# A change to a kernel

A Trainium2 kernel in raw Bass. Each change is traced through the code before it is run; then its result is given, and at the end why.

## The inputs

From the reference program:

~~~python
D_MODEL = 1024
BATCH = 1
SEQ = 256
DEPTH = 2
CHUNK = 64
Q_BLOCK = 128
MLA_HEADS = 8
MLA_Q_LORA = 384
MLA_KV_LORA = 256
MLA_NOPE_DIM = 64
MLA_ROPE_DIM = 32
MLA_V_DIM = 64
ROPE_THETA = 10000.0
SWA_Q_HEADS = 8
SWA_KV_HEADS = 2
SWA_HEAD_DIM = 64
SWA_WINDOW = 128
SWA_WINDOW_CHUNKS = SWA_WINDOW // CHUNK
DENSE_FF = 2816
N_EXPERTS = 8
TOP_K = 2
EXPERT_FF = 3584
N_DENSE = (DEPTH + 1) // 2
N_MOE = DEPTH // 2
N_BRANCHES = 2
RMS_EPS = 1e-6
NEG_INF = -1e30
IN_SIZES = (
    MLA_Q_LORA,
    MLA_KV_LORA,
    MLA_ROPE_DIM,
    SWA_Q_HEADS * SWA_HEAD_DIM,
    SWA_KV_HEADS * SWA_HEAD_DIM,
    SWA_KV_HEADS * SWA_HEAD_DIM,
    N_BRANCHES * D_MODEL,
)
IN_COLS = sum(IN_SIZES)
IN_OFFSETS = [int(v) for v in np.cumsum(IN_SIZES)[:-1]]
kernel_name = "hybrid_mla_swa_sink_moe_streaming"
_drawn_inputs = setup_inputs
def setup_inputs(seed: int = 0) -> dict:
    key = jax.random.key(seed)
    ks = jax.random.split(key, 32)
    f32 = jnp.float32
    def nrm(k, shape, fan_in):
        return jax.random.normal(k, shape, f32) * (fan_in ** -0.5)
    def gain(k, shape):
        return 1.0 + 0.1 * jax.random.normal(k, shape, f32)
    return {
        "x": jax.random.normal(ks[0], (BATCH, SEQ, D_MODEL), f32),
        "g_attn_norm": gain(ks[1], (DEPTH, D_MODEL)),
        "w_in": nrm(ks[2], (DEPTH, D_MODEL, IN_COLS), D_MODEL),
        "b_gate": 0.1 * jax.random.normal(ks[3], (DEPTH, N_BRANCHES * D_MODEL), f32),
        "g_q_norm": gain(ks[4], (DEPTH, MLA_Q_LORA)),
        "w_q_up": nrm(ks[5], (DEPTH, MLA_Q_LORA, MLA_HEADS * (MLA_NOPE_DIM + MLA_ROPE_DIM)), MLA_Q_LORA),
        "g_kv_norm": gain(ks[6], (DEPTH, MLA_KV_LORA)),
        "w_kv_up": nrm(ks[7], (DEPTH, MLA_KV_LORA, MLA_HEADS * (MLA_NOPE_DIM + MLA_V_DIM)), MLA_KV_LORA),
        "sinks": jax.random.normal(ks[8], (DEPTH, SWA_Q_HEADS), f32),
        "w_br_mla": nrm(ks[9], (DEPTH, MLA_HEADS * MLA_V_DIM, D_MODEL), MLA_HEADS * MLA_V_DIM),
        "w_br_swa": nrm(ks[10], (DEPTH, SWA_Q_HEADS * SWA_HEAD_DIM, D_MODEL), SWA_Q_HEADS * SWA_HEAD_DIM),
        "w_out": nrm(ks[11], (DEPTH, D_MODEL, D_MODEL), D_MODEL),
        "g_ffn_norm": gain(ks[12], (DEPTH, D_MODEL)),
        "dense_w_gate": nrm(ks[13], (N_DENSE, D_MODEL, DENSE_FF), D_MODEL),
        "dense_w_up": nrm(ks[14], (N_DENSE, D_MODEL, DENSE_FF), D_MODEL),
        "dense_w_down": nrm(ks[15], (N_DENSE, DENSE_FF, D_MODEL), DENSE_FF),
        "w_router": nrm(ks[16], (N_MOE, D_MODEL, N_EXPERTS), D_MODEL),
        "moe_w_gate": nrm(ks[17], (N_MOE, N_EXPERTS, D_MODEL, EXPERT_FF), D_MODEL),
        "moe_w_up": nrm(ks[18], (N_MOE, N_EXPERTS, D_MODEL, EXPERT_FF), D_MODEL),
        "moe_w_down": nrm(ks[19], (N_MOE, N_EXPERTS, EXPERT_FF, D_MODEL), EXPERT_FF),
        "g_final": gain(ks[20], (D_MODEL,)),
    }
def setup_inputs(seed=0):
    import zlib
    import numpy as np
    out = dict(_drawn_inputs(seed))
    spreads = {}
    factors = {'g_q_norm': 3.485, 'sinks': 2.873}
    for name, (base, spread) in spreads.items():
        noise = np.random.default_rng([zlib.crc32(name.encode()), seed]).standard_normal(out[name].shape)
        drawn = base * np.exp(spread * noise) if base else spread * noise
        out[name] = __import__('jax').numpy.asarray(drawn.astype(out[name].dtype))
    for name, factor in factors.items():
        out[name] = (out[name] * factor).astype(out[name].dtype)
    return out
~~~

## The kernel

This version passes the check below. Parts that the changes do not touch are left out, as marked.

~~~python
from contextlib import ExitStack
import concourse.bass as bass
from concourse import mybir
F32 = mybir.dt.float32
F32R = mybir.dt.float32r
I32 = mybir.dt.int32
ALU = mybir.AluOpType
ACT = mybir.ActivationFunctionType
AX = mybir.AxisListType.X
P = 128
D = 1024
SEQ = 256
NB = SEQ // P
KD = D // P
DEPTH = 2
# ... lines 16 to 19 left out
HALF = ROPE // 2
# ... lines 21 to 24 left out
NE = 8
# ... lines 26 to 37 left out
UNIT = 2048
HALVED = 2
R = 6
S = 3
N = 512
# ... lines 43 to 46 left out
EG = EFF // N
EU = 6 * EG
# ... lines 49 to 51 left out
K_SIN = K_COS + NB * HALF
K_DIST = K_SIN + NB * HALF
K_IDENT = K_DIST + SEQ
K_BEFORE = K_IDENT + P
K_IOTA = K_BEFORE + P
K_LOWER = K_IOTA + SEQ
K_KEY = K_LOWER + NE * NE
K_ALL = K_KEY + NE
SMALL = P // 2
QUARTER = P // 4
WIDE = 3 * QUARTER
SMALL_AT = (0, 2, 5, 7)
# ... lines 64 to 73 stand in the diff
for kind in range(2):
    for b in range(NB):
# ... lines 76 to 80 left out
LAST = [max(f for f, x in enumerate(FILLS) if x[:2] == (kind, b)) for kind in range(2) for b in range(NB)]
MLA_FILLS = sum(x[0] == 0 for x in FILLS)
EXPS = [sum(len(x[2]) for x in FILLS[:f + 1]) for f in range(NF)]
AUG = QK + NB
# ... lines 85 to 91 stand in the diff
        units.append((w[k0 * P:(k0 + kt) * P, c0:c0 + n].rearrange("(k p) n -> p k n", p=P), kt, n))
    for l in range(DEPTH):
# ... lines 94 to 130 left out
    UM = len(units)
    assert UM == at[1, "ffn"]
    with ExitStack() as ctx:
        used = [(nc.sbuf_base + 31) // 32 * 32]
        def place(name, shape, dt, offset=None):
            size = 4
            for s in shape[1:]:
                size *= s
            if offset is None:
                offset = used[0]
                used[0] += (size + 31) // 32 * 32
            assert offset + size <= nc.sbuf_usable_end, (name, offset + size)
            return nc.alloc_sbuf_tensor_at(name, shape, dt, offset=offset)
        def sem(name):
            return ctx.enter_context(nc.semaphore(name))
        o_raw = used[0]
        raw = place("raw", [P, R, UNIT], F32)
        o_w = used[0]
        parts = place("parts", [P, S, 2, UNIT], F32R)
        whi, wlo = parts[:, :, 0, :], parts[:, :, 1, :]
        xs = place("xs", [P, NB, D], F32)
# ... lines 152 to 159 left out
        o_o = used[0]
# ... lines 161 to 182 left out
        gout = place("gout", [P, NB, D], F32, o_xn)
        gfin = place("gfin", [P, D], F32, o_g + 8192)
        xT = place("xT", [P, KD + KD * SEQ], F32, o_g)
        xf = place("xf", [P, 2, NB, 4, P], F32, o_o)
# ... lines 187 to 193 stand in the diff
        av_again = place("av_again", [P, 2, N], F32, o_qT + 4096)
        o_own = used[0]
        place("own_pair", [P, 2, UNIT], F32)
        pairs = [place(f"pair{i}", [P, 2, UNIT], F32, o) for i, o in enumerate(
            [o_raw + 8 * UNIT * i for i in range(R // 2)] + [o_o + 8192, o_qT, o_h, o_g] + [o_w + 8 * UNIT * i for i in range(S)]
            + [o_own])]
# ... lines 200 to 205 stand in the diff
        o_pT = used[0]
        pT = place("pT", [P, 2, N], F32)
        halves = place("halves", [P, 2, N], F32, o_pT)
        o_cst = used[0]
# ... lines 210 to 229 left out
        rank = place("rank", [P, NB, NE], F32, o_sx + 1088)
# ... lines 231 to 233 left out
        psum8 = place("psum8", [P, NB], F32, o_sx + 1312)
        comb = place("comb", [P, NB, NE], F32, o_sx + 1344)
        pos = place("pos", [P, NB, NE], F32, o_sx + 1408)
        most = place("most", [P, 1], F32, o_sx + 1472)
# ... lines 238 to 256 stand in the diff
        past = place("past", [P, NB, AGAIN, NE], F32, o_sx + 3744)
        comb_again = place("comb_again", [P, NB, AGAIN, NE], F32, o_sx + 3872)
        o_pick = used[0]
# ... lines 260 to 265 stand in the diff
        TB = T + DN
        ident = cst[:, K_IDENT:K_IDENT + P]
        before = cst[:, K_BEFORE:K_BEFORE + P]
        LOW, QK_PAIR, H_PAIR, G_PAIR, W_PAIR = (R // 2 + i for i in range(5))
        OWN_PAIR = W_PAIR + S
        raw_landed = [sem(f"raw_landed{i}") for i in range(R)]
        pair_landed = raw_landed[::2] + [sem(f"pair_landed{i}") for i in range(LOW, len(pairs))]
        EARLY_PAIRS = [LOW, QK_PAIR, H_PAIR] + list(range(W_PAIR, W_PAIR + S))
        hi_done = sem("hi_done")
        lo_done = sem("lo_done")
        unit_used = sem("unit_used")
        const_landed = pair_landed[LOW]
        gain_landed = sem("gain_landed")
        last_landed = sem("last_landed")
        LAST_UNIT = UM + NE * EU - 1
        x_landed = sem("x_landed")
        turned_landed = pair_landed[W_PAIR:W_PAIR + 3]
        first_landed = pair_landed[QK_PAIR:QK_PAIR + HALVED]
        first_hi, first_lo = sem("first_hi"), sem("first_lo")
        sink_landed = sem("sink_landed")
# ... lines 286 to 316 left out
        x_added = layered("x_added")
        silu_done, ff_ready = layered("silu_done"), layered("ff_ready")
        ff_T, ff_hi, ff_lo = layered("ff_T"), layered("ff_hi"), layered("ff_lo")
        down_done = sem("down_done")
        slots_turned = sem("slots_turned")
        wr_gained, half_out = sem("wr_gained"), sem("half_out")
        turned_out = sem("turned_out")
        logits_done = sem("logits_done")
        mask_ready, counted = sem("mask_ready"), sem("counted")
        lmax_ready, lexp_done = sem("lmax_ready"), sem("lexp_done")
        routed, selected, comb_ready = sem("routed"), sem("selected"), sem("comb_ready")
        picked, gathered = sem("picked"), sem("gathered")
# ... lines 329 to 346 stand in the diff
        FIRST_PAIRS = [OWN_PAIR, 1, H_PAIR, 2, QK_PAIR, LOW, G_PAIR, FREED_W[0], 0] + FREED_W[1:]
        LAST_ROUND = len(FIRST_PAIRS)
        PAIRS = NE * EU // 2
# ... lines 350 to 355 left out
        def place_loads():
            order = list(FIRST_PAIRS)
            held = {}
# ... lines 359 to 366 stand in the diff
                placed[g] = (pair, held.get(pair), loads[pair])
                held[pair] = g
            return placed, loads, held[G_PAIR]
        PLACED, LOADS, LAST_IN_G = place_loads()
# ... lines 371 to 426 left out
        def side_by_side(o, even, odd, w_even, w_odd, start, stop):
            nc.tensor.matmul(o[:SMALL], even, w_even, start=start, stop=stop)
            return nc.tensor.matmul(o[SMALL:], odd, w_odd, start=start, stop=stop)
        def quarter(o, at, tokens, w, start, stop):
            return nc.tensor.matmul(o[at * QUARTER:(at + 1) * QUARTER], tokens, w, start=start, stop=stop,
                                    tile_position=(0, at * QUARTER))
# ... lines 433 to 444 left out
        OUT = [DN, A[2:]]
        COUNTS = [A[2]] + DN
        def is_small(e):
            return e in SMALL_AT
# ... lines 449 to 457 stand in the diff
            return T[b] if j < DG else A[2 + b]
        def down_order(j):
            if j < DG:
                return [(b, h, [DN, T][b][h]) for b in range(NB) for h in range(2)]
# ... lines 462 to 464 left out
        def _(sp):
# ... lines 466 to 471 left out
            def load(u, src, kt, n, e=None):
                if u >= UM:
                    sp.wait_ge(lo_done, u - R + 1 - NE * EU + times(e, EU))
# ... lines 475 to 478 left out
            def load_pair(g, src):
                pair, held, _ = PLACED[g]
# ... lines 481 to 576 left out
        def _(act):
            own = [0]
            def done(ins):
                own[0] += 1
                ins.then_inc(act_own, 1)
                return own[0]
# ... lines 583 to 811 left out
            def tokens_high(i, n, e, bank):
                act.wait_ge(gathered, 2 * n + i + 1 + e * 2)
                for kk in range(4):
                    k = 4 * i + kk
                    c = G_LAYER + G_FFN + k
                    nc.scalar.activation(heTh[:, k, :], bank[:, kk * P:(kk + 1) * P], ACT.Copy, scale=gcol[:, c:c + 1]
                                         ).then_inc(he_hi, 1)
            def small_sums(e, j, u):
                act.wait_ge(unit_used, u + (2 if e < NE - 1 else 3))
                nc.scalar.activation(halves[:SMALL, 0, :], A[j % 2][SMALL:, :], ACT.Copy).then_inc(small_out, 1)
                act.wait_ge(folded, EG * e + j + 1)
                nc.scalar.activation(one_sg[:SMALL], one_sg[:SMALL], ACT.Silu).then_inc(silu_done[1], 1)
                act.wait_ge(unit_used, u + 4)
                if j:
                    act.wait_ge(ff_ready[1], EG * e + j)
                nc.scalar.activation(halves[:SMALL, 1, :], A[2 + j % 2][SMALL:, :], ACT.Copy).then_inc(small_out, 1)
            def wide_sums(e, j, u):
                gate, up = A[j % 2], A[2 + j % 2]
                act.wait_ge(unit_used, u + 3)
                nc.scalar.activation(pT[QUARTER:2 * QUARTER, 0, :], gate[3 * QUARTER:, :], ACT.Copy).then_inc(wide_out, 1)
                act.wait_ge(unit_used, u + 4)
                if e or j:
                    act.wait_ge(ff_ready[1], EG * e + j)
                nc.scalar.activation(pT[2 * QUARTER:WIDE, 1, :], up[:QUARTER, :], ACT.Copy).then_inc(wide_out, 1)
                act.wait_ge(folded, EG * e + j + 1)
                nc.scalar.activation(one_sg[:WIDE], one_sg[:WIDE], ACT.Silu).then_inc(silu_done[1], 1)
# ... lines 838 to 882 stand in the diff
                for j in range(EG + 1):
                    u = base + group_at(j)
                    ahead.to(u + (5 if j < EG else 2))
                    if j:
                        act.wait_ge(ff_T[1], j + e * EG)
                        nc.scalar.activation(aTh[:, (j - 1) % 2], turned_bank(j)[:].rearrange("p (k t) -> p k t", k=4),
                                             ACT.Copy).then_inc(ff_hi[1], 1)
                    if j == EG:
                        ahead.to(u + 3)
                    if j < EG:
                        act.wait_ge(unit_used, u + 2 + e * EU)
                        if j >= 2:
                            act.wait_ge(ff_ready[1], EG * n + j - 1 + e * EG)
                        nc.scalar.activation(sg_again[:, j % 2, :], A[j % 2][:], ACT.Silu).then_inc(silu_done[1], 1)
                    if j == 1:
                        act.wait_ge(cw_T, e + 2)
                        nc.scalar.activation(cwT[:], T[1][:, :SEQ], ACT.Copy).then_inc(cw_out, 1)
                ahead.to(base + EU)
                act.wait_ge(unit_used, base + EU + e * EU)
# ... lines 902 to 945 left out
        def _(dve):
            own = [0]
            def done(ins):
                own[0] += 1
                ins.then_inc(dve_own, 1)
                return own[0]
            def settle():
                dve.wait_ge(dve_own, own[0])
# ... lines 954 to 1260 left out
            nc.vector.sem_inc(lmax_ready, 1)
            done(nc.vector.tensor_tensor(outdone[:], key[:].unsqueeze(1).broadcast_to([P, NE, NE]),
                                         key[:].unsqueeze(2).broadcast_to([P, NE, NE]), ALU.is_gt))
            settle()
# ... lines 1265 to 1284 stand in the diff
            settle()
            done(nc.vector.tensor_scalar(flag[:], most[:], 0.5, None, ALU.is_gt))
            settle()
            nc.vector.sem_inc(routed, 1)
            settle()
            nc.vector.tensor_copy(expert_at[:], order[:]).then_inc(routed, 1)
            def combine():
# ... lines 1292 to 1298 left out
                nc.vector.tensor_tensor(comb[:], pe8[:], psum8[:].unsqueeze(2).broadcast_to([P, NB, NE]), ALU.mult
                                        ).then_inc(comb_ready, 1)
            def pick_next(e):
# ... lines 1302 to 1313 stand in the diff
            def choose(col, chosen_before):
                nc.vector.tensor_copy(posc[:], past[:].rearrange("p b r e -> p b (r e)")[:, :, bass.ds(col, 1)].rearrange(
                    "p b a -> p (b a)")).then_inc(selected, 1)
                dve.wait_ge(selected, chosen_before + 1)
                for b in range(NB):
                    nc.vector.tensor_scalar(pick[:, b], cst[:, K_IOTA:K_IOTA + P],
                                            posc[:, b:b + 1], None, ALU.is_equal).then_inc(picked, 1)
# ... lines 1321 to 1330 left out
            def weigh_last():
# ... lines 1332 to 1335 left out
                nc.vector.tensor_reduce(posc[:], last_pos[:], AX, ALU.add).then_inc(selected, 1)
                nc.vector.tensor_reduce(combc[:], last_comb[:], AX, ALU.add).then_inc(selected, 1)
                dve.wait_ge(selected, 2)
                slots = cst[:, K_IOTA:K_IOTA + SMALL].unsqueeze(1).broadcast_to([P, 2, SMALL])
                for b in range(NB):
# ... lines 1341 to 1352 stand in the diff
                    k = 4 * i + kk
                    c = G_LAYER + G_FFN + k
                    nc.vector.scalar_tensor_tensor(
                        heTl[:, k, :], bank[:, kk * P:(kk + 1) * P], gcol[:, c:c + 1],
                        heTh[:, k, :].bitcast(F32), ALU.mult, ALU.subtract).then_inc(he_lo, 1)
            def add_spread(b, banks, full, value, added):
                for h in range(2):
                    dve.wait_ge(full, value + h)
                    c = xs[:, b, h * N:(h + 1) * N]
                    nc.vector.tensor_tensor(c, banks[h][:], c, ALU.add).then_inc(added, 1)
            def turn_gated(e, j):
                settle()
                dve.wait_ge(ff_ready[1], EG * e + j + 1)
                for i in range(slots_of(e) // QUARTER):
                    slots = slice(i * QUARTER, (i + 1) * QUARTER)
# ... lines 1368 to 1371 left out
            def small_gated(e, j):
                gate, up = A[j % 2], A[2 + j % 2]
# ... lines 1374 to 1382 left out
                nc.vector.tensor_tensor(one_av[:SMALL], one_av[:SMALL], one_sg[:SMALL], ALU.mult
                                        ).then_inc(ff_ready[1], 1)
                turn_gated(e, j)
            def wide_gated(e, j):
                gate, up = A[j % 2], A[2 + j % 2]
                third = slice(2 * QUARTER, WIDE)
                dve.wait_ge(wide_out, wide_copies(e, j, 1))
                nc.vector.tensor_tensor(one_sg[:WIDE], gate[:WIDE, :], pT[:WIDE, 0, :], ALU.add).then_inc(folded, 1)
                dve.wait_ge(wide_out, wide_copies(e, j, 2))
# ... lines 1392 to 1394 left out
                dve.wait_ge(wide_out, wide_copies(e, j, 4))
                dve.wait_ge(slots_turned, EG * e + j)
                nc.vector.tensor_tensor(one_av[:WIDE], pT[:WIDE, 1, :], one_sg[:WIDE], ALU.mult
                                        ).then_inc(ff_ready[1], 1)
                turn_gated(e, j)
            def expert(e):
# ... lines 1401 to 1437 stand in the diff
                for j in range(EG + 1):
                    u = base + group_at(j)
# ... lines 1440 to 1446 left out
                    if j < EG:
                        ahead.to(u + (7 if j < EG - 1 else 6))
                        dve.wait_ge(unit_used, u + 4 + e * EU)
                        dve.wait_ge(silu_done[1], EG * n + j + 1 + e * EG)
                        nc.vector.tensor_tensor(av_again[:, j % 2], A[2 + j % 2][:], sg_again[:, j % 2], ALU.mult
                                                ).then_inc(ff_ready[1], 1)
                ahead.to(base + EU)
                dve.wait_ge(unit_used, base + EU + e * EU)
                nc.vector.tensor_copy(oe[:, N:], DN[1][:]).then_inc(oe_dve, 1)
# ... lines 1456 to 1507 left out
        def _(pe):
# ... lines 1509 to 1551 left out
            for l in range(DEPTH):
# ... lines 1553 to 1679 left out
                def values(f):
# ... lines 1681 to 1866 left out
            def small_products(e, u, h, bank, border):
                w = there(e, u)
                for kk in range(0, 4, 2):
                    k = 4 * h + kk
                    if border:
                        pe.wait_ge(he_hi, 8 * e + k + 2)
# ... lines 1873 to 1875 left out
            def small_down(e, u, j, i, q):
                w = there(e, u)
                for h in range(2):
                    last = side_by_side(DN[h], aTf[:, q, 2 * i, :SMALL], aTf[:, q, 2 * i + 1, :SMALL],
                                        w[:, h * N:(h + 1) * N], w[:, D + h * N:D + (h + 1) * N],
                                        j == 1 and i == 0, j == EG and i == 1)
                    if u == LAST_UNIT and h == 0:
                        last.then_inc(half_out, 1)
                last.then_inc(unit_used, 1)
            def hold_residual():
                pe.wait_ge(x_added[1], X_AGAIN)
                for i, bank in HELD.items():
                    b, h = i // 2, i % 2
                    nc.tensor.matmul(bank[:], ident, xs[:, b, h * N:(h + 1) * N], start=True, stop=False)
            def last_spread():
                for b in range(NB):
# ... lines 1892 to 1900 stand in the diff
                def product(o, at, kk, group, w, first, last):
                    return quarter(o, at, heTf[:, 4 * h + kk, group * QUARTER:(group + 1) * QUARTER],
# ... lines 1903 to 1949 left out
            def turn_weights(count):
                pe.wait_ge(weighed, NB * count)
                for b in range(NB):
# ... lines 1953 to 1964 stand in the diff
                    if j < EG:
                        if j >= 2:
                            pe.wait_ge(silu_done[1], EG * e + j - 1)
                        for h in range(2):
# ... lines 1969 to 1974 stand in the diff
                        for h in range(2):
                            small_products(e, u + 1 + 2 * h, h, A[2 + j % 2], False)
# ... lines 1977 to 1980 left out
            def last_expert(e):
                for j in range(EG + 1):
                    u = UM + e * EU + group_at(j)
                    if j < EG:
                        if j >= 2:
                            pe.wait_ge(silu_done[1], EG * e + j - 1)
# ... lines 1987 to 1993 stand in the diff
                    if j < EG:
# ... lines 1995 to 1998 left out
            def wide_expert(e):
                for j in range(EG + 1):
                    u = UM + e * EU + group_at(j)
                    if j < EG:
                        if j >= 2:
                            pe.wait_ge(silu_done[1], EG * e + j - 1)
                            pe.wait_ge(ff_ready[1], EG * e + j - 1)
                        if j == 0:
                            pe.wait_ge(he_hi, 8 * e + 4)
# ... lines 2008 to 2013 stand in the diff
                        wide_pair(e, u + 2, 1, A[j % 2], A[2 + j % 2])
# ... lines 2015 to 2018 left out
            def expert_again(base, n, e):
# ... lines 2020 to 2028 left out
                def turn_again(j):
                    q = (j - 1) % 2
                    pe.wait_ge(ff_ready[1], EG * n + j + e * EG)
# ... lines 2032 to 2081 left out
            with pe.If(more > 0):
                pe.wait_ge(last_added, 2 * NB)
# ... lines 2084 to 2091 stand in the diff
        @block.gpsimd
        def _(pool):
            pool.wait_ge(x_landed, 16)
            for src, dst in enumerate((qT, kT)):
                pool.dma_start(dst[QK:AUG], mask_rows[:, src:src + 1, :].broadcast_to([NB, HEADS, SEQ])
                               ).then_inc(rows_landed, 16)
# ... lines 2098 to 2139 stand in the diff
_INS = ["x", "w_in", "b_gate", "w_q_up", "w_kv_up", "sinks", "w_br_mla", "w_br_swa", "w_out", "dense_w_gate",
        "dense_w_up", "dense_w_down", "w_router", "moe_w_in", "moe_w_down", "g_final"]
# ... lines 2142 to 2151 left out
    both = np.stack([w[0].reshape(NE, 2, 4, P, EG, N).transpose(0, 4, 1, 3, 2, 5) for w in (gate, up)], axis=4)
# ... lines 2153 to 2181 left out
def kernel(**inputs):
# ... lines 2183 to 2186 left out
    arrays, args = {}, []
    laid = {"moe_w_in": pairs_of_columns(np.asarray(inputs["moe_w_gate"]), np.asarray(inputs["moe_w_up"])),
            "moe_w_down": pairs_of_rows(np.asarray(inputs["moe_w_down"]))}
    for name in _INS:
        a = laid[name] if name in laid else np.ascontiguousarray(np.asarray(inputs[name]))
        arrays[f"in_{name}"] = a
        args.append(nc.dram_tensor(f"in_{name}", a.shape, F32, kind="ExternalInput").ap())
    arrays["in_x_turned"] = turned_input(inputs["x"], inputs["g_attn_norm"])
    args.append(nc.dram_tensor("in_x_turned", (P, KD + KD * SEQ), F32, kind="ExternalInput").ap())
    arrays["in_gain_columns"] = columns_of_gains(*(inputs[f"g_{n}_norm"] for n in ("attn", "q", "kv", "ffn")))
    args.append(nc.dram_tensor("in_gain_columns", (P, DEPTH * G_LAYER), F32, kind="ExternalInput").ap())
    arrays["shape_constants"] = shape_constants()
    args.append(nc.dram_tensor("shape_constants", (P, K_ALL), F32, kind="ExternalInput").ap())
# ... lines 2200 to 2206 stand in the diff
~~~

## The check

Each version is built for the chip and then run in the instruction-level simulator with its race detector on. The run must end, and the outputs must be finite and agree with the reference within bounds. A version can fail by a data race, a semaphore race, a deadlock, NaN or inf, wrong values, a read of memory that it has not written, or a refusal by the build. The simulator fills memory that was never written with NaN and refuses most reads of bytes that still belong to an earlier tile.

## Change 1, to the kernel above

~~~diff
--- before.py
+++ after.py
@@ -64,10 +64,7 @@
 RANK_AT = (7, 0, 4, 1, 2, 5, 3, 6)
 LAST_RANK = RANK_AT[NE - 1]
 AGAIN = 2
-SHIFT = (NE - len(SMALL_AT)) * (WIDE - SMALL)
-ROWS = (NE - 1) * SMALL + SHIFT
-def first_row(rank):
-    return min(rank * WIDE, rank * SMALL + SHIFT, LAST_RANK * SMALL + SHIFT)
+GROUPS_IN = ((0, 1, 2, 1), (2, 1, 2, 0))
 G_LAYER = KD + KQ + KKV + KD
 G_ATTN, G_Q, G_KV, G_FFN = 0, KD, KD + KQ, KD + KQ + KKV
 FILLS = []
@@ -85,7 +82,7 @@
 QT_FILLS = 8
 def trunk(nc, x, w_in, b_gate, w_q_up, w_kv_up, sinks, w_br_mla, w_br_swa, w_out, dense_w_gate, dense_w_up,
           dense_w_down, w_router, moe_w_in, moe_w_down, g_final, x_turned, gain_columns, consts,
-          mask_rows, out, rows_out):
+          mask_rows, out):
     units = []
     at = {}
     def rows(w, k0, kt, c0, n):
@@ -187,7 +184,6 @@
         squares = place("squares", [P, N], F32, o_pj + 8192)[:]
         o_qT = used[0]
         qT = place("qT", [P, HEADS, SEQ], F32)
-        back = [place(f"back{b}", [P, 2, D], F32, o) for b, o in enumerate((o_w, o_w + 4 * UNIT))]
         o_kT = used[0]
         kT = place("kT", [P, HEADS, SEQ], F32)
         sg_again = place("sg_again", [P, 2, N], F32, o_qT)
@@ -200,6 +196,8 @@
         o_bg = used[0]
         bg = place("bg", [P, 2, N], F32)
         oe = place("oe", [P, D], F32, o_bg)
+        oe_high = place("oe_high", [P, N], F32R, o_bg)
+        oe_low = place("oe_low", [P, N], F32R, o_bg + 4 * N)
         o_sx = used[0]
         sx = place("sx", [P, 2, N], F32)
         rt = place("rt", [P, 4, NB * HEADS * HALF], F32, o_sx)
@@ -238,19 +236,15 @@
         flag = place("flag", [P, 1], I32, o_sx + 1504)
         posc = place("posc", [P, NB], F32, o_sx + 1536)
         combc = place("combc", [P, NB], F32, o_sx + 1568)
-        fit, row, turn_pos, row_out, kept, kept_comb, chosen, part = (
-            place(f"slot_{n}", [P, NB, NE], F32, o_sx + 2048 + 64 * i) for i, n in enumerate(
-                ("fit", "row", "turn_pos", "row_out", "kept", "kept_comb", "chosen", "part")))
-        row_sum = place("row_sum", [P, NB], F32, o_sx + 2560)
-        back_w = place("back_w", [P, 2, NB], F32, o_sx + 2592)
+        turn_pos, turn_comb = (place(f"turn_{n}", [P, NB, NE], F32, o_sx + 2048 + 64 * i) for i, n in enumerate(("pos", "comb")))
+        comb_at = place("comb_at", [P, NE, NB], F32, o_sx + 2176)
         next_pos = place("next_pos", [P, NB], F32, o_sx + 2624)
         is_next = place("is_next", [P, NE], F32, o_sx + 2688)
-        slot_out = place("slot_out", [P, 2, NB], I32, o_sx + 2656)
         outdone = place("outdone", [P, NE, NE], F32, o_sx + 2720)
         taken = place("taken", [P, NE, NE], F32, o_sx + 2976)
-        key, place_of, small, rank_row, room, is_last, not_last, excess, order, small_row = (
+        key, place_of, small, room, is_last, excess, order = (
             place(f"turn_{n}", [P, NE], F32, o_sx + 3232 + 32 * i) for i, n in enumerate(
-                ("key", "place", "small", "row", "room", "is_last", "not_last", "excess", "order", "small_row")))
+                ("key", "place", "small", "room", "is_last", "excess", "order")))
         expert_at = place("expert_at", [P, NE], I32, o_sx + 3584)
         last_pos = place("last_pos", [P, NB, NE], F32, o_sx + 3616)
         last_comb = place("last_comb", [P, NB, NE], F32, o_sx + 3680)
@@ -260,6 +254,8 @@
         pick = place("pick", [P, NB, P], F32)
         wrg = place("wrg", [P, KD * NE + P - NE], F32, o_pick)
         cw = place("cw", [P, NB, P], F32, o_cst + 4 * K_DIST)
+        slots_of_tokens = [place("slots_of_tokens0", [P, SEQ], F32R, o_o + 7168),
+                           place("slots_of_tokens1", [P, SEQ], F32R, o_cst + 4 * K_DIST)]
         A = [ctx.enter_context(nc.psum_tensor(f"A{i}", [P, N], F32)) for i in range(4)]
         T = [ctx.enter_context(nc.psum_tensor(f"T{i}", [P, N], F32)) for i in range(2)]
         DN = [ctx.enter_context(nc.psum_tensor(f"DN{i}", [P, N], F32)) for i in range(2)]
@@ -329,18 +325,17 @@
         he_hi, he_lo = sem("he_hi"), sem("he_lo")
         cw_T, cw_out = sem("cw_T"), sem("cw_out")
         weighed = sem("weighed")
-        rows_landed_out, weights_known, back_landed = sem("rows_out"), sem("weights_known"), sem("back_landed")
-        pool_own = sem("pool_own")
+        picks_turned, picks_out = sem("picks_turned"), sem("picks_out")
+        oe_hi, oe_lo, spread_full = sem("oe_hi"), sem("oe_lo"), sem("spread_full")
         small_out, wide_out, folded = sem("small_out"), sem("wide_out"), sem("folded")
         oe_full, oe_act, oe_dve = sem("oe_full"), sem("oe_act"), sem("oe_dve")
         last_full, last_added, last_squared = sem("last_full"), sem("last_added"), sem("last_squared")
         X_DENSE = 4 + 4 * DG
-        X_AGAIN = 4 + 2 * NB
+        X_AGAIN = 4 + 2 * NB * (NE - 1)
         def times(e, per):
             return 0 if e is None else e * per
         def in_main(u):
             return UM <= u < UM + NE * EU
-        BACK_PAIR = W_PAIR
         FREED_W = [W_PAIR + u % S for u in range(UM - S, UM)]
         LATE = 6
         OWN_AT = at[1, "gate"]
@@ -359,8 +354,7 @@
             loads = [sum(raw_slot(u) == s for u in range(UM)) for s in range(0, R, 2)] + [int(p in EARLY_PAIRS) for p in range(LOW, len(pairs))]
             placed = {}
             for g in range(PAIRS):
-                pair = next(i for i in order if (g < PAIRS - EU // 2 or i != BACK_PAIR)
-                            and (g < PAIRS - LAST_ROUND or i != G_PAIR))
+                pair = next(i for i in order if g < PAIRS - LAST_ROUND or i != G_PAIR)
                 order.remove(pair)
                 order.append(pair)
                 loads[pair] += 1
@@ -449,9 +443,9 @@
         def slots_of(e):
             return SMALL if is_small(e) else WIDE
         def copies(e, j, up=0):
-            return (2 * EG + 1) * SMALL_AT.index(e) + 2 * j + up + 1
+            return 2 * EG * SMALL_AT.index(e) + 2 * j + up + 1
         def wide_copies(e, j, i):
-            return (4 * EG + 3) * (e - sum(s < e for s in SMALL_AT)) + 4 * j + i
+            return 4 * EG * (e - sum(s < e for s in SMALL_AT)) + 4 * j + i
         def turned_bank(j):
             return T[1] if j == EG else T[(j - 1) % 2]
         def turned(j, b):
@@ -838,45 +832,37 @@
                 nc.scalar.activation(pT[:QUARTER, 1, :], up[3 * QUARTER:, :], ACT.Copy).then_inc(wide_out, 1)
                 nc.scalar.activation(pT[QUARTER:2 * QUARTER, 1, :], up[QUARTER:2 * QUARTER, :], ACT.Copy
                                      ).then_inc(wide_out, 1)
+            def output_high(e, h):
+                act.wait_ge(unit_used, UM + (e + 1) * EU)
+                act.wait_ge(spread_full, 4 * e + 2 * h)
+                nc.scalar.activation(oe_high[:], DN[h][:], ACT.Copy).then_inc(oe_hi, 1)
             def expert(e):
                 following = e < NE - 1
                 for j in range(EG + 1):
                     u = UM + e * EU + group_at(j)
                     if e and j == 0:
-                        act.wait_ge(oe_act, e)
-                        act.wait_ge(oe_dve, e)
-                        r, w = first_row(RANK_AT[e - 1]), slots_of(e - 1)
-                        act.dma_start(rows_out[r:r + w, :], oe[:w, :]).then_inc(rows_landed_out, 16)
+                        output_high(e - 1, 1)
                     if j < EG and is_small(e):
                         small_sums(e, j, u)
                     elif j < EG:
                         wide_sums(e, j, u)
-                    if e == NE - 1 and j == 1:
+                    if following and j == 3:
+                        act.wait_ge(picks_turned, e + 1)
+                        act.wait_ge(spread_full, 4 * e)
+                        for v in range(1 if is_small(e) else 2):
+                            nc.scalar.activation(slots_of_tokens[v][:], T[1][:, v * SEQ:(v + 1) * SEQ], ACT.Copy
+                                                 ).then_inc(picks_out, 1)
+                    if e == NE - 1 and j == 3:
                         act.wait_ge(cw_T, 1)
                         nc.scalar.activation(cwT[:], T[1][:, :SEQ], ACT.Copy).then_inc(cw_out, 1)
                     if following and j >= EG - 1:
                         tokens_in(j - EG + 1, e + 1, T[j - EG + 1])
-                if e:
-                    act.wait_ge(rows_landed_out, 16 * e)
-                if e == NE - 1:
+                if following:
+                    output_high(e, 0)
+                else:
                     nc.scalar.activation(st[:, 14:15], eps[:], ACT.Sqrt)
                     act.wait_ge(half_out, 2)
                     nc.scalar.activation(oe[:, 0:N], DN[0][:], ACT.Copy).then_inc(oe_act, 1)
-                    return
-                act.wait_ge(unit_used, UM + (e + 1) * EU)
-                if is_small(e):
-                    if e:
-                        act.wait_ge(oe_dve, e)
-                    nc.scalar.activation(halves[:SMALL, 0, :], DN[0][SMALL:, :], ACT.Copy).then_inc(small_out, 1)
-                    nc.scalar.activation(halves[:SMALL, 1, :], DN[1][SMALL:, :], ACT.Copy).then_inc(oe_act, 1)
-                else:
-                    act.wait_ge(ff_ready[1], EG * (e + 1))
-                    nc.scalar.activation(pT[QUARTER:2 * QUARTER, 0, :], DN[0][3 * QUARTER:, :], ACT.Copy
-                                         ).then_inc(wide_out, 1)
-                    nc.scalar.activation(pT[2 * QUARTER:WIDE, 1, :], DN[1][:QUARTER, :], ACT.Copy).then_inc(wide_out, 1)
-                    nc.scalar.activation(oe[:QUARTER, N:], DN[1][3 * QUARTER:, :], ACT.Copy).then_inc(wide_out, 1)
-                    nc.scalar.activation(oe[QUARTER:2 * QUARTER, N:], DN[1][QUARTER:2 * QUARTER, :], ACT.Copy
-                                         ).then_inc(oe_act, 1)
             def expert_again(base, n, e):
                 ahead = Lead(act, split_hi, base, base + EU, e)
                 ahead.next += S
@@ -1265,20 +1251,14 @@
             done(nc.vector.tensor_reduce(place_of[:], outdone[:], AX, ALU.add))
             settle()
             done(nc.vector.tensor_scalar(small[:], place_of[:], NE - len(SMALL_AT) - 0.5, None, ALU.is_gt))
-            done(nc.vector.tensor_scalar(small_row[:], place_of[:], float(SMALL), float(SHIFT), ALU.mult, ALU.add))
             settle()
             done(nc.vector.tensor_tensor(taken[:], place_of[:].unsqueeze(1).broadcast_to([P, NE, NE]),
                                          ranks.unsqueeze(2).broadcast_to([P, NE, NE]), ALU.is_equal))
-            done(nc.vector.scalar_tensor_tensor(rank_row[:], place_of[:], float(WIDE), small_row[:], ALU.mult, ALU.min))
             done(nc.vector.tensor_scalar(is_last[:], place_of[:], float(LAST_RANK), None, ALU.is_equal))
-            done(nc.vector.tensor_scalar(not_last[:], place_of[:], float(LAST_RANK), None, ALU.not_equal))
             done(nc.vector.tensor_scalar(room[:], small[:], float(SMALL - WIDE), float(WIDE), ALU.mult, ALU.add))
             settle()
             done(nc.vector.tensor_tensor(taken[:], taken[:], ranks.unsqueeze(1).broadcast_to([P, NE, NE]), ALU.mult))
             done(nc.vector.tensor_tensor(excess[:], counts, room[:], ALU.subtract))
-            done(nc.vector.tensor_tensor(fit[:], pos[:], room[:].unsqueeze(1).broadcast_to([P, NB, NE]), ALU.is_lt))
-            done(nc.vector.scalar_tensor_tensor(row[:], rank_row[:].unsqueeze(1).broadcast_to([P, NB, NE]),
-                                               float(first_row(LAST_RANK)), pos[:], ALU.min, ALU.add))
             settle()
             done(nc.vector.tensor_reduce(most[:], excess[:], AX, ALU.max))
             done(nc.vector.tensor_reduce(order[:], taken[:], AX, ALU.add))
@@ -1302,12 +1282,16 @@
                 r, w = RANK_AT[e], slots_of(e)
                 done(nc.vector.tensor_scalar(is_next[:], place_of[:], float(r), None, ALU.is_equal))
                 settle()
-                done(nc.vector.tensor_tensor(turn_pos[:], pos[:], is_next[:].unsqueeze(1).broadcast_to([P, NB, NE]),
-                                             ALU.mult))
+                chosen = is_next[:].unsqueeze(1).broadcast_to([P, NB, NE])
+                dve.wait_ge(comb_ready, 1)
+                done(nc.vector.tensor_tensor(turn_pos[:], pos[:], chosen, ALU.mult))
+                done(nc.vector.tensor_tensor(turn_comb[:], comb[:], chosen, ALU.mult))
                 settle()
                 done(nc.vector.tensor_reduce(next_pos[:], turn_pos[:], AX, ALU.add))
+                done(nc.vector.tensor_reduce(comb_at[:, e], turn_comb[:], AX, ALU.add))
                 settle()
                 dve.wait_ge(gathered, 2 * e)
+                dve.wait_ge(picks_turned, e)
                 for b in range(NB):
                     nc.vector.tensor_scalar(pick[:, b, :w], cst[:, K_IOTA:K_IOTA + w], next_pos[:, b:b + 1], None,
                                             ALU.is_equal).then_inc(picked, 1)
@@ -1341,12 +1325,16 @@
                     nc.vector.tensor_scalar(cw[:, b].rearrange("p (r s) -> p r s", r=2), slots,
                                             posc[:, b:b + 1], combc[:, b:b + 1], ALU.is_equal, ALU.mult
                                             ).then_inc(weighed, 1)
-            def add_back(b, r):
-                dve.wait_ge(back_landed, 16 * 2 * NB)
-                dve.wait_ge(weights_known, 1)
-                dve.wait_ge(x_added[1], 4 + 2 * b + r)
-                nc.vector.scalar_tensor_tensor(xs[:, b, :], back[b][:, r, :], back_w[:, r, b:b + 1], xs[:, b, :],
-                                               ALU.mult, ALU.add).then_inc(x_added[1], 1)
+            def output_low(e, h):
+                dve.wait_ge(oe_hi, 2 * e + h + 1)
+                nc.vector.tensor_tensor(oe_low[:], DN[h][:], oe_high[:].bitcast(F32), ALU.subtract).then_inc(oe_lo, 1)
+            def add_outputs(e, h):
+                for b in range(NB):
+                    c = xs[:, b, h * N:(h + 1) * N]
+                    weight = comb_at[:, e, b:b + 1] if e else comb[:, b, 0:1]
+                    dve.wait_ge(spread_full, 4 * e + 2 * h + b + 1)
+                    dve.wait_ge(x_added[1], 4 + 4 * e)
+                    nc.vector.scalar_tensor_tensor(c, T[b][:], weight, c, ALU.mult, ALU.add).then_inc(x_added[1], 1)
             def tokens_low(i, n, e, bank):
                 dve.wait_ge(he_hi, 8 * n + 4 * i + 4 + e * 8)
                 for kk in range(4):
@@ -1401,37 +1389,28 @@
                 for j in range(EG + 1):
                     if e == 0 and j == 0:
                         combine()
-                    if e == NE - 2 and j == EG - 2:
+                    if e and j == 0:
+                        add_outputs(e - 1, 0)
+                        output_low(e - 1, 1)
+                    if e and j == 1:
+                        add_outputs(e - 1, 1)
+                    if e == NE - 1 and j == 2:
+                        dve.wait_ge(spread_full, 4 * e)
                         weigh_last()
                     if j < EG and is_small(e):
                         small_gated(e, j)
                     elif j < EG:
                         wide_gated(e, j)
-                    if e == NE - 1 and 4 <= j < 4 + NB:
-                        for r in range(2):
-                            add_back(j - 4, r)
-                    if e < NE - 1 and j == 2:
+                    if e < NE - 1 and j == 4:
                         pick_next(e + 1)
-                if e:
-                    dve.wait_ge(rows_landed_out, 16 * e)
-                if e == NE - 1:
+                if e < NE - 1:
+                    output_low(e, 0)
+                    if is_small(e):
+                        done(nc.vector.memset(pT[:QUARTER, 0, :], 0.0))
+                        settle()
+                else:
                     dve.wait_ge(unit_used, UM + NE * EU)
                     nc.vector.tensor_copy(oe[:, N:], DN[1][:]).then_inc(oe_dve, 1)
-                elif is_small(e):
-                    dve.wait_ge(small_out, copies(e, EG))
-                    done(nc.vector.tensor_tensor(oe[:SMALL, :N], DN[0][:SMALL, :], halves[:SMALL, 0, :], ALU.add))
-                    dve.wait_ge(oe_act, e + 1)
-                    nc.vector.tensor_tensor(oe[:SMALL, N:], DN[1][:SMALL, :], halves[:SMALL, 1, :], ALU.add
-                                            ).then_inc(oe_dve, 1)
-                    dve.wait_ge(oe_dve, e + 1)
-                    done(nc.vector.memset(pT[:QUARTER, 0, :], 0.0))
-                    settle()
-                else:
-                    third = slice(2 * QUARTER, WIDE)
-                    dve.wait_ge(wide_out, wide_copies(e, EG, 1))
-                    done(nc.vector.tensor_tensor(oe[:WIDE, :N], DN[0][:WIDE, :], pT[:WIDE, 0, :], ALU.add))
-                    dve.wait_ge(wide_out, wide_copies(e, EG, 2))
-                    nc.vector.tensor_tensor(oe[third, N:], DN[1][third, :], pT[third, 1, :], ALU.add).then_inc(oe_dve, 1)
             def expert_again(base, n, e):
                 ahead = Lead(dve, split_lo, base, base + EU, e)
                 ahead.next += S
@@ -1892,9 +1871,9 @@
                     for h in range(2):
                         i = 2 * b + h
                         if i == 0:
-                            pe.wait_ge(oe_act, NE)
+                            pe.wait_ge(oe_act, 1)
                         if i == 1:
-                            pe.wait_ge(oe_dve, NE)
+                            pe.wait_ge(oe_dve, 1)
                         nc.tensor.matmul(HELD.get(i, A[0])[:], cwT[:, b * P:(b + 1) * P], oe[:, h * N:(h + 1) * N],
                                          start=i not in HELD, stop=True).then_inc(last_full, 1)
             def wide_pair(e, u, h, gate, up):
@@ -1953,12 +1932,36 @@
                     last = nc.tensor.transpose(T[1][:, b * P:(b + 1) * P], cw[:, b], ident)
                 last.then_inc(cw_T, 1)
             def down(e, j):
-                if e and j == 1:
-                    pe.wait_ge(oe_act, e)
-                    pe.wait_ge(oe_dve, e)
                 pe.wait_ge(slots_turned, EG * e + j)
                 for i in range(2):
                     (small_down if is_small(e) else wide_down)(e, UM + e * EU + down_at(j - 1, EG) + i, j, i, (j - 1) % 2)
+            def turn_picks(e):
+                pe.wait_ge(x_added[1], 4 + 4 * e)
+                for v in range(1 if is_small(e) else 2):
+                    for b in range(NB):
+                        o = T[1][:, v * SEQ + b * P:v * SEQ + (b + 1) * P]
+                        if is_small(e):
+                            last = side_by_side(o, pick[:, b, :SMALL], pick[:, b, :SMALL], ident, ident, True, True)
+                        else:
+                            for q, group in enumerate(GROUPS_IN[v]):
+                                last = quarter(o, q, pick[:, b, group * QUARTER:(group + 1) * QUARTER], ident, True, True)
+                last.then_inc(picks_turned, 1)
+            def spread_outputs(e, h):
+                pe.wait_ge(he_hi, 8 * (e + 2))
+                pe.wait_ge(picks_out, sum(1 if is_small(i) else 2 for i in range(e + 1)))
+                pe.wait_ge(oe_lo, 2 * e + h + 1)
+                if h:
+                    pe.wait_ge(x_added[1], 4 + 4 * e + 2)
+                slots = slots_of_tokens[0 if is_small(e) else h]
+                for b in range(NB):
+                    nc.tensor.matmul(T[b][:], slots[:, b * P:(b + 1) * P], oe_high[:], start=True, stop=False)
+                    nc.tensor.matmul(T[b][:], slots[:, b * P:(b + 1) * P], oe_low[:], start=False, stop=True
+                                     ).then_inc(spread_full, 1)
+            def between_halves(e, j):
+                if e and j < 2:
+                    spread_outputs(e - 1, j)
+                if e < NE - 1 and j == 3:
+                    turn_picks(e)
             def small_expert(e):
                 for j in range(EG + 1):
                     u = UM + e * EU + group_at(j)
@@ -1969,6 +1972,7 @@
                             small_products(e, u + 2 * h, h, A[j % 2], j == 0)
                     if j == EG:
                         gather_next(1, e + 1)
+                    between_halves(e, j)
                     if j < EG:
                         if j >= 2:
                             pe.wait_ge(ff_ready[1], EG * e + j - 1)
@@ -1987,7 +1991,8 @@
                             pe.wait_ge(ff_ready[1], EG * e + j - 1)
                         small_products(e, u, 0, A[j % 2], j == 0)
                         small_products(e, u + 1, 0, A[2 + j % 2], False)
-                    if j == 1:
+                    between_halves(e, j)
+                    if j == 3:
                         turn_weights(1)
                     if j == EG - 1:
                         hold_residual()
@@ -2008,6 +2013,7 @@
                         wide_pair(e, u, 0, A[j % 2], A[2 + j % 2])
                     if j == EG:
                         gather_next(1, e + 1)
+                    between_halves(e, j)
                     if j < EG:
                         if j == 0:
                             pe.wait_ge(he_hi, 8 * e + 8)
@@ -2084,8 +2090,8 @@
                 with pe.Fori(0, AGAIN * NE) as e:
                     head(NE, e)
                     expert_again(UM + NE * EU, NE, e)
-                    pe.wait_ge(oe_act, NE + 1 + e)
-                    pe.wait_ge(oe_dve, NE + 1 + e)
+                    pe.wait_ge(oe_act, 2 + e)
+                    pe.wait_ge(oe_dve, 2 + e)
                     for b in range(NB):
                         spread(b, DN, oe_full)
                         pe.wait_ge(x_added[1], X_AGAIN + 2 * b + 2 + e * 4)
@@ -2098,42 +2104,6 @@
             pool.dma_start(sk[:], sinks.rearrange("(a l) h -> a l h", a=1).broadcast_to([P, DEPTH, HEADS])
                            ).then_inc(sink_landed, 16)
             pool.dma_start(wr[:], w_router[0].rearrange("(k p) e -> p k e", p=P)).then_inc(router_landed, 16)
-            own = [0]
-            def done(ins):
-                own[0] += 1
-                ins.then_inc(pool_own, 1)
-            def settle():
-                pool.wait_ge(pool_own, own[0])
-            def of_turn(r, values, out):
-                done(pool.tensor_scalar(chosen[:], rank[:], float(r), None, ALU.is_equal))
-                settle()
-                done(pool.tensor_tensor(part[:], chosen[:], values[:], ALU.mult))
-                settle()
-                for w in (4, 2):
-                    done(pool.tensor_tensor(part[:, :, :w], part[:, :, :w], part[:, :, w:2 * w], ALU.add))
-                    settle()
-                done(pool.tensor_tensor(out, part[:, :, 0], part[:, :, 1], ALU.add))
-                settle()
-            pool.wait_ge(routed, 1)
-            done(pool.tensor_tensor(kept[:], fit[:], not_last[:].unsqueeze(1).broadcast_to([P, NB, NE]), ALU.mult))
-            settle()
-            done(pool.tensor_tensor(row_out[:], row[:], kept[:], ALU.mult))
-            pool.wait_ge(comb_ready, 1)
-            done(pool.tensor_tensor(kept_comb[:], comb[:], kept[:], ALU.mult))
-            settle()
-            for r in range(2):
-                of_turn(r, row_out, row_sum[:])
-                done(pool.tensor_copy(slot_out[:, r, :], row_sum[:]))
-                of_turn(r, kept_comb, back_w[:, r, :])
-            pool.sem_inc(weights_known, 1)
-            pool.wait_ge(gathered, 2 * NE)
-            pool.wait_ge(rows_landed_out, 16 * (NE - 1))
-            pool.wait_ge(unit_used, UM + (NE - 1) * EU)
-            for b in range(NB):
-                for r in range(2):
-                    pool.indirect_dma_start(back[b][:, r, :], None, rows_out,
-                                            bass.IndirectOffsetOnAxis(ap=slot_out[:, r, b:b + 1], axis=0)
-                                            ).then_inc(back_landed, 16)
             pool.wait_ge(unit_used, used_by(LAST_IN_G))
             pool.dma_start(gfin[:], g_final.rearrange("(a d) -> a d", a=1).broadcast_to([P, D])
                            ).then_inc(gfin_landed, 16)
@@ -2200,7 +2170,6 @@
     arrays["shape_mask_rows"] = shape_mask_rows()
     args.append(nc.dram_tensor("shape_mask_rows", (NB, 2, SEQ), F32, kind="ExternalInput").ap())
     args.append(nc.dram_tensor("out", (1, SEQ, D), F32, kind="ExternalOutput").ap())
-    args.append(nc.dram_tensor("outputs_by_slot", (ROWS, D), F32).ap())
     trunk(nc, *args)
     r = run_bass_kernel_spmd(nc, [arrays], core_ids=[0])
     return r.results[0]["out"]
~~~

### Trace

1. Hunks in order.
- Constants: SHIFT, ROWS, first_row, rows_out and `back` go; GROUPS_IN is new.
- `oe_high` and `oe_low` (F32R) alias `oe` at o_bg and o_bg+2048.
- `turn_comb` and `comb_at` are new. `slots_of_tokens` sit at o_o+7168 and over `cw` (K_DIST).
- New semaphores: picks_turned, picks_out, oe_hi, oe_lo, spread_full. X_AGAIN = 4+4*7 = 32.
- The BACK_PAIR exclusion goes. `copies` and `wide_copies` lose their end-of-expert terms.
- ACT: output_high, copies out of T[1] at j==3, cwT copy moved to j==3, end-of-expert folds removed.
- DVE: the routing is trimmed and pick_next gains comb_at. output_low and add_outputs are new, weigh_last moves to e=7 j=2, pick_next to j==4.
- PE: oe waits are renumbered and `down` loses two waits. turn_picks, spread_outputs and between_halves are new.
- Pool: the gather-back block goes.

2. Counts. EG = 3584/512 = 7.
- small_out rises by 2 per j, giving 14 per small expert, which matches `2 * EG`. wide_out rises by 4 per j, giving 28, which matches `4 * EG`.
- x_added[1]: 4 + 7 experts × 4 = 32 = X_AGAIN.
- spread_full ends at 28, oe_hi and oe_lo at 14.
- picks_out: experts 0..6 give 1,2,1,2,2,1,2, matching the sum in spread_outputs.
- oe_act and oe_dve are now incremented once in the main part, so waits of 1 and `2 + e` agree. The again-loop increment of `oe_act` on ACT is left out.

3. Space. Byte ranges at o_sx:
- turn_pos 2048..2112, turn_comb 2112..2176, comb_at 8×2×4 = 64 B at 2176..2240, below next_pos at 2624.
- Seven tiles from 3232 end at 3456, below 3584.
- `slots_of_tokens0` covers o_o+7168..8192 and ends where the LOW pair starts. `xf` is 2·2·4·128·4 = 8192 B at o_o, so it overlaps those bytes. The readers of `xf` are left out.
- `slots_of_tokens1` is 1024 B, exactly `cw`.

4. Are the slot layouts right?
- The old folds show DN[0] as groups (0,1,2,1) and DN[1] as (2,1,2,0). Quadrant 3 of DN[0] was added into group 1. Quadrant 0 of DN[1] was added into group 2 and quadrant 3 went to group 0.
- GROUPS_IN states the same, so the spread matmul over 128 partitions sums the duplicates.
- Small experts repeat slots 0..63 on both halves, matching `side_by_side`.
- All 128 partitions of DN and of the T[1] columns copied are written.

5. Does the boundary chain deadlock? Take e=0 to 1.
- PE finishes `down(0,7)`, so unit_used = UM+42.
- ACT output_high(0,0) raises oe_hi to 1, and DVE output_low raises oe_lo to 1.
- PE at e=1, j=0 runs spread_outputs(0,0). It needs he_hi ≥ 16, given by ACT's tokens_in at j=6,7 of expert 0, and picks_out ≥ 1, given at j=3. spread_full becomes 2.
- ACT output_high(0,1) waits for 4·0+2 = 2, and oe_hi becomes 2. DVE add_outputs(0,0) brings x_added to 6, and output_low(0,1) brings oe_lo to 2.
- PE at j=1 needs oe_lo ≥ 2 and x_added ≥ 6, and spread_full becomes 4. DVE adds at j=1 bring x_added to 8. turn_picks(1) at j=3 needs 8.
- No cycle arises. For e=7, the last trip, spread_outputs(6,·) needs he_hi ≥ 64 = 8 experts × 8, which is reached.

6. The removed waits in `down` (`oe_act`, `oe_dve` at j==1) protected DN from the new group's start.
- At j=1 `between_halves` precedes `down`, if down follows as the order of the printed hunks suggests; the call is left out.
- spread_outputs(e-1,1) waits `oe_lo ≥ 2(e-1)+2`, and oe_lo follows oe_hi. Both banks have therefore been read before PE moves on.
- ACT and DVE reads of one DN bank are ordered by `dve.wait_ge(oe_hi, ...)`.

7. Reuse of oe_high and oe_low.
- output_high(e,h) waits spread_full ≥ 4e+2h, which is every matmul that read the previous contents. The earlier output_low read is covered through oe_lo → PE → spread_full.
- The oe_low rewrite waits on oe_hi and inherits that order.
- The last expert's write `oe[:, 0:N]` waits on half_out, a PE increment far behind spread(6,1). The Trainium skill's page "TensorE: Matmul & The Clock Gate" states that matmuls end in program order.

8. Banks T[0] and T[1].
- spread(e,0) writes them after he_hi ≥ 8(e+2). DVE's tokens_low is not called in any printed line for the main loop.
- spread(e,1) waits for the h=0 adds. turn_picks(e) waits x_added ≥ 4+4e, so the h=1 reads are done. ACT's copy waits on picks_turned.
- gather_next into T follows at j=6,7. PE's silu_done waits at j ≥ 5 place the j=3 copy before it.
- For e=7, `turn_weights(1)` writes T[1] at j=3 after `weighed`. weigh_last sits on DVE after add_outputs(6,1), and its increments complete behind those adds on the in-order queue.
- `cw` is rewritten after `spread_full ≥ 28`, so slots_of_tokens1 is no longer read.

9. Same-engine hazards on DVE.
- add_outputs(e,h) waits x_added ≥ 4+4e, covering the previous expert's write of the same xs slice. comb_at was settled in pick_next.
- `pick` is rewritten at j=4 after `picks_turned ≥ e` and `gathered ≥ 2e`.
- The memset of `pT[:QUARTER, 0]` lost `wait_ge(oe_dve, e + 1)`. Its last reader in small_gated is left out. output_low's oe_hi wait descends from down(e,7), which waits on slots_turned, which follows ff_ready. That closes the hazard transitively.

10. The weight for expert 0: `comb_at[:, e, b:b + 1] if e else comb[:, b, 0:1]`.
- comb_at[:,0] is never written, since pick_next runs for e+1 ≥ 1. Turn 0 therefore uses the column of expert index 0.
- This is right only if turn 0 is always expert 0. RANK_AT[0] = 7 is the lowest place, and `key` draws on a K_KEY constant of NE entries.
- The passing code also has no pick_next(0) in the printed loop, which fits a fixed first expert whose weights load before routing. The lines computing `key` and the first pick are left out, so the printed lines show no mismatch.
- Tokens outside the expert, or beyond the room, have all-zero pick rows in the columns that turn_picks reads, and add zero.

11. Operand legality.
- spread matmuls take F32R on both sides with full 128-column outputs. oe_high, oe_low and the slots are written by ACT or DVE under F32R names, the same form as heTh/heTl. 0/1 picks are exact.
- turn_picks uses F32 with outputs at quadrant starts matching `tile_position`.
- Several start=True groups in T[1] do not accumulate. The Trainium skill's page "PSUM — Partial Sum Buffer" allows such packing.
- output_low and add_outputs each take one PSUM tensor input.

12. Dropping BACK_PAIR returns that pair to rotation. PLACED and LOADS are recomputed by the same function, and no reader of `back` remains. Pool keeps its `used_by(LAST_IN_G)` wait.

13. Weighing. No printed line gives a certain fault. The riskiest new access is ACT's write of `slots_of_tokens0` over the last 1 KiB of `xf`, ordered by `act.wait_ge(picks_turned, e + 1)`, with the readers of `xf` unprinted. Next comes the start of DN at j=1, closed by `pe.wait_ge(oe_lo, 2 * e + h + 1)`. The forecast is a pass, with a race through the aliased bytes as the main residual risk.

Verdict before the run: it passes the check (chance of passing: 62 in 100).

### Result

The version failed with a data race.

~~~text
PsumBankConflict: PSUM bank conflict (core 0): PE WRITE(A1) and the earlier DVE READ(A1) both use PSUM bank 1, partitions 0-31, and nothing orders them: the earlier instruction is DVE instruction #1323 and engine PE is only synchronized with DVE instructions through #1322.
Prior Instruction I-6130 : DVE TensorTensor wait:S[small_out]>=53 out=[dt.float32@one_sg_64_set:[[512, 64], [1, 512]]] in=[dt.float32@A1_set:[[512, 64], [1, 512]], dt.float32@halves_106_set:[[1024, 64], [1, 512]]] op=AluOpType.add  update:S[folded]++1
Current Instruction I-12886 :  PE Matmult wait:S[x_added1]>=32 out=[dt.float32@A1_set:[[512, 128], [1, 512]]] in=[dt.float32@xs_51_set+512:[[2048, 128], [1, 512]], dt.float32@cst_109_set+320:[[904, 128], [1, 128]]] start_tensor_calc=True stop_tensor_calc=False tile_size=(128, 128) tile_position=(0, 0) 
~~~

## Trying a fix

PE's write is `hold_residual`, called in `last_expert` at j=6: it waits x_added1 >= 32 and puts xs+512 into A1. The earlier DVE read waits small_out >= 53. For e=7, `copies` gives 14*3 + 2*5 + 1 = 53, so it is the gate fold of `small_gated(7, 5)`. Before the change, the last `add_back` calls ran at j=5 after that fold, so X_AGAIN also freed the bank. Now `add_outputs(6, 1)` reaches 32 at j=1. PE's own j=6 wait on DVE is only ff_ready >= 54, raised at j=4. The repair must wait for j=5's reads: ff_ready[1] >= 55, that is EG * NE - 1. It follows both of DVE's folds in the queue, which a wait on `folded` alone would not. Keeping x_added still orders the xs reads.

~~~diff
--- before.py
+++ after.py
@@ -1864,4 +1864,5 @@
             def hold_residual():
                 pe.wait_ge(x_added[1], X_AGAIN)
+                pe.wait_ge(ff_ready[1], EG * NE - 1)
                 for i, bank in HELD.items():
                     b, h = i // 2, i % 2
~~~

ff_ready[1] reaches 55 after the j=5 gate and up reads, so A1, and likely A3 if it is held, are free. ACT's copies from those banks precede it through small_out, and so does its j=3 copy of T[1]. The old x_added wait came later in DVE's j=5 work, so this wait should not deadlock. It changes no count or space. The main risk is a second fault behind this one, in the final spread or the again-loop, where many lines are left out. Chance of passing: 82 in 100.

The patched version passed the check.

The pass confirms the cause. The patch was not run on a chip. It cures the fault: `gate` and `up` are both read before that `ff_ready[1]` increment. It keeps every part of the change, but `hold_residual` again follows the j=5 multiply, an overlap given up. The try guessed at left-out lines for DVE's second fold, and for A3 as it marked with "likely". The printed lines show no other place to mend.

## Why change 1 failed

The rule comes from the Trainium skill's page "PSUM — Partial Sum Buffer": two engines on one bank × quadrant need a semaphore between them. Before the change, the place of `add_back` in DVE's queue, behind `small_gated` of the same step, supplied that order through `x_added[1]`.

On a chip, a late DVE would meet a collision error or read the residual in place of the gate sums (not run).

The trace in hindsight. No step visited `hold_residual`. Step 2 stopped at "x_added[1]: 4 + 7 experts × 4 = 32 = X_AGAIN", which checked the total but not when it is reached. The removal of `add_back` was never examined for the order it carried. The printed code showed the gap:
- The old calls sat under `4 <= j < 4 + NB`, after `small_gated`, while the new last increment comes at j=1.
- `HELD` is left out, but A0 and A2 are in use at j=6, so A1 was a likely member.

Step 8 reaches a conclusion that holds, but its bound of j ≥ 5 is off by one. PE's silu_done wait at j=5 is 7e+4, the Silu of j=3, which precedes the T[1] copy. Only the wait at j=6 lies behind that copy.

Step 13's forecast of a pass was wrong, and neither risk it ranked was the fault. The overlap with `xf` that it ranked first stands unchanged in the patched version.

To carry over. When a change moves or replaces the instructions that raise a semaphore to a waited value, find every waiter on that value. For each one, check what else the old increment's position in the engine's stream ordered, such as earlier PSUM reads, and not only that the total still matches.
